# A change to a kernel

A Trainium2 kernel in Tile. Each change is traced through the code before it is run; then its result is given, and at the end why.

## The inputs

From the reference program:

~~~python
D_MODEL = 1024
BATCH = 1
SEQ = 1024
DEPTH = 1
HEAD_DIM = 64
DIL_PAIRS = ((128, 1), (512, 4), (2048, 16))
N_DIL_GROUPS = len(DIL_PAIRS)
HEADS_PER_DIL_GROUP = 4
N_DIL_HEADS = N_DIL_GROUPS * HEADS_PER_DIL_GROUP
DIL_WIDTH = N_DIL_HEADS * HEAD_DIM
DIL_OUT_WIDTH = HEADS_PER_DIL_GROUP * HEAD_DIM
N_FOX_HEADS = 8
FOX_WIDTH = N_FOX_HEADS * HEAD_DIM
FOX_BLOCK = 128
N_BRANCHES = 2
D_FF = -(-8 * D_MODEL // (3 * 256)) * 256
RMS_EPS = 1e-6
NEG_INF = -1e30
ATTN_SCALE = HEAD_DIM ** -0.5
IN_COLS = 3 * DIL_WIDTH + 3 * FOX_WIDTH + N_FOX_HEADS + N_BRANCHES * D_MODEL
kernel_name = 'hybrid_dilated_fox_gated_block'
_drawn_inputs = setup_inputs
def setup_inputs(seed: int = 0) -> dict:
    key = jax.random.key(seed)
    ks = jax.random.split(key, 13)
    f32 = jnp.float32
    def dense(k, shape, fan_in, gain=1.0):
        return jax.random.normal(k, shape, f32) * (gain * fan_in ** -0.5)
    return {
        'x': jax.random.normal(ks[0], (BATCH, SEQ, D_MODEL), f32),
        'norm_mix_g': 1.0 + 0.01 * jax.random.normal(ks[1], (DEPTH, D_MODEL), f32),
        'w_in': dense(ks[2], (DEPTH, D_MODEL, IN_COLS), D_MODEL),
        'b_fgt': jax.random.uniform(ks[3], (DEPTH, N_FOX_HEADS), f32, 1.0, 4.0),
        'b_gate': 0.01 * jax.random.normal(ks[4], (DEPTH, N_BRANCHES * D_MODEL), f32),
        'w_dil_out': dense(ks[5], (DEPTH, DIL_OUT_WIDTH, D_MODEL), DIL_OUT_WIDTH),
        'w_fox_out': dense(ks[6], (DEPTH, FOX_WIDTH, D_MODEL), FOX_WIDTH),
        'w_out': dense(ks[7], (DEPTH, D_MODEL, D_MODEL), D_MODEL),
        'norm_ffn_g': 1.0 + 0.01 * jax.random.normal(ks[8], (DEPTH, D_MODEL), f32),
        'w_ffn_in': dense(ks[9], (DEPTH, D_MODEL, 2 * D_FF), D_MODEL),
        'w_ffn_down': dense(ks[10], (DEPTH, D_FF, D_MODEL), D_FF),
        'norm_final_g': 1.0 + 0.01 * jax.random.normal(ks[11], (D_MODEL,), f32),
    }
def setup_inputs(seed=0):
    import zlib
    import numpy as np
    out = dict(_drawn_inputs(seed))
    spreads = {}
    factors = {'norm_mix_g': 8.0, 'b_gate': 30.178, 'norm_ffn_g': 34.111, 'norm_final_g': 31.996}
    for name, (base, spread) in spreads.items():
        noise = np.random.default_rng([zlib.crc32(name.encode()), seed]).standard_normal(out[name].shape)
        drawn = base * np.exp(spread * noise) if base else spread * noise
        out[name] = __import__('jax').numpy.asarray(drawn.astype(out[name].dtype))
    for name, factor in factors.items():
        out[name] = (out[name] * factor).astype(out[name].dtype)
    return out
~~~

## The kernel

This version passes the check below. Parts that the changes do not touch are left out, as marked.

~~~python
from contextlib import ExitStack
import concourse.bass as bass
import concourse.tile as tile
from concourse import bass_isa, mybir
from concourse.masks import make_identity
from concourse._compat import with_exitstack
F32 = mybir.dt.float32
F32R = mybir.dt.float32r
I32 = mybir.dt.int32
AF = mybir.ActivationFunctionType
ALU = mybir.AluOpType
PSUM = bass.MemoryType.PSUM
P = 128
D = 1024
S = 1024
KT = D // P
NT = S // P
HALF = 512
DH = 64
SCALE = DH ** -0.5
EPS = 1e-6
DIL_W = 768
FOX_W = 512
# ... lines 24 to 26 left out
DFF = 2816
NFF = DFF // P
NEG = -1e30
BIG = 1e33
SLOPES = [2.0 ** (-8.0 * k / 12.0) for k in range(1, 13)]
class Pair:
    def __init__(self, hi, lo):
        self.hi, self.lo = hi, lo
    def __getitem__(self, idx):
        return Pair(self.hi[idx], self.lo[idx])
# ... lines 37 to 53 left out
):
# ... lines 55 to 57 left out
    def pool_of(name, bufs, side="left"):
        return tc.tile_pool(name=name, bufs=bufs, side=side, reuse_waits="tile")
    wpool = ctx.enter_context(tc.tile_pool(name="wpool", bufs=2))
    cpool = ctx.enter_context(tc.tile_pool(name="cpool", bufs=1))
    small = ctx.enter_context(tc.tile_pool(name="small", bufs=4))
    right = ctx.enter_context(tc.tile_pool(name="right", bufs=1, side="right")).tile([P, 88], F32, name="right")
# ... lines 64 to 66 left out
    psd = ctx.enter_context(tc.tile_pool(name="psd", bufs=6, space=PSUM))
    psf = ctx.enter_context(tc.tile_pool(name="psf", bufs=2, space=PSUM))
    dpool = ctx.enter_context(tc.tile_pool(name="dpool", bufs=1, space=bass.MemoryType.DRAM))
    o_dram = dpool.tile([6, P, S], F32, name="o_dram")
    uid = [0]
    def nm(s):
        uid[0] += 1
        return f"{s}_{uid[0]}"
    def pd():
        return psd.tile([P, HALF], F32, tag="d", name=nm("pd"))
    def split(hi, lo, src):
        nc.scalar.activation(out=hi, in_=src, func=AF.Copy)
        return nc.vector.tensor_tensor(out=lo, in0=src, in1=hi.bitcast(F32), op=ALU.subtract)
    def mm3(psum, w, m, start, stop):
        nc.tensor.matmul(psum, w.hi, m.hi, start=start, stop=False)
        nc.tensor.matmul(psum, w.hi, m.lo, start=False, stop=False)
        last_mm[0] = nc.tensor.matmul(psum, w.lo, m.hi, start=False, stop=stop)
    last_mm = [None]
    last_w = [None]
    def load_w(src, kt, n, tag="w", bufs=2, pool=None, chunk=None, rpool=None, rbufs=2, shared=0, between=None):
        pool = pool or wpool
        row = -(-n // P) * P
        hi = pool.tile([P, kt, row], F32R, tag=tag + "h", name=nm("wh"), bufs=bufs)
        lo = pool.tile([P, kt, row], F32R, tag=tag + "l", name=nm("wl"), bufs=bufs)
        chunk = chunk or n
        for c0 in range(0, n, chunk):
            cs = slice(c0, min(n, c0 + chunk))
            own = rpool and c0 >= shared
            raw = (rpool if own else wpool).tile([P, kt, cs.stop - c0], F32, tag="wr", name=nm("wr"),
                                                 bufs=rbufs if own else 2)
            last_w[0] = nc.sync.dma_start(out=raw[:], in_=src[:, cs].rearrange("(k p) c -> p k c", p=P))
            if between and c0 == chunk:
                between()
# ... lines 100 to 102 left out
    ident = cpool.tile([P, P], F32, name="ident")
    make_identity(nc, ident[:])
    ones = cpool.tile([P, P], F32, name="ones")
    epst = cpool.tile([P, 1], F32, name="epst")
    nc.gpsimd.memset(epst[:], EPS)
    def load_gain(pool, g):
        t = pool.tile([P, D], F32, tag="gain", name=nm("gain"), bufs=1)
        nc.scalar.dma_start(out=t[:], in_=g.broadcast_to([P, D]))
        return t
    def rstd(ss, by_sqrt):
        def tiny(n):
            return small.tile([P, 1], F32, tag=n, name=nm(n))
# ... lines 115 to 126 left out
        nc.vector.tensor_scalar(out=t2[:], in0=t2[:], scalar1=-0.5, scalar2=1.5,
                                op0=ALU.mult, op1=ALU.add)
        nc.vector.tensor_scalar(out=r[:], in0=y[:], scalar1=t2[:, 0:1], scalar2=None, op0=ALU.mult)
        return r
    def norm_transpose(xt, gain, hT, col, pool, by_sqrt, bufs=2):
        hn = pool.tile([P, D], F32, tag="hn", name=nm("hn"), bufs=bufs)
        ss = small.tile([P, 1], F32, tag="ss", name=nm("ss"))
# ... lines 134 to 137 left out
        for k0 in range(0, KT, 4):
            pt = psf.tile([P, HALF], F32, tag="f", name=nm("pt"))
            for k in range(4):
                nc.tensor.transpose(pt[:, k * P:(k + 1) * P], hn[:, (k0 + k) * P:(k0 + k + 1) * P],
                                    ident[:])
            p4 = pt[:].rearrange("p (k t) -> p k t", k=4)
            split(hT.hi[:, k0:k0 + 4, col:col + P], hT.lo[:, k0:k0 + 4, col:col + P], p4)
    def projT1(w, h2, evac, hh):
        pt = pd()
        for k in range(KT):
            mm3(pt[:], w[:, k], h2[hh][:, k], k == 0, k == KT - 1)
        evac(hh, pt)
    def projT(w, h2, evac, kt=KT):
        pt = [pd(), pd()]
        for k in range(kt):
            for hh in range(2):
                m = h2[hh][:, k]
                nc.tensor.matmul(pt[hh][:], w.hi[:, k], m.hi, start=(k == 0), stop=False)
                nc.tensor.matmul(pt[hh][:], w.hi[:, k], m.lo, start=False, stop=False)
            for hh in range(2):
                m = h2[hh][:, k]
                nc.tensor.matmul(pt[hh][:], w.lo[:, k], m.hi, start=False, stop=(k == kt - 1))
        for hh in range(2):
            evac(hh, pt[hh])
    hT_t = hpool.tile([P, 2, KT, S], F32R, name="hT_t")
    hT_all = Pair(hT_t[:, 0], hT_t[:, 1])
    hT = [hT_all[:, :, hh * HALF:(hh + 1) * HALF] for hh in range(2)]
    g_dram = dpool.tile([2 * KT, P, S], F32, name="g_dram")
    fqk_dram = dpool.tile([2, 4, P, S], F32, name="fqk_dram")
    vf_dram = dpool.tile([NT, P, FOX_W], F32, name="vf_dram")
    dqk_dram = dpool.tile([2, 3, 2, P, S], F32, name="dqk_dram")
    vd_dram = dpool.tile([3, NT, P, 256], F32, name="vd_dram")
    STR = ((1, 4, 8), (1, 8, 8))
    def view(t, r):
        return t.rearrange("p (i r) -> p r i", r=r)
    def ahead(pool, c0, dst, dl=1, sc=1.0):
        pf = [psf.tile([P, HALF], F32, tag="f", name=nm("pf")) for _ in range(2)]
        w = load_w(w_in[:, c0:c0 + P], KT, P)
        for hh in range(2):
            for k in range(KT):
                mm3(pf[hh][:], w[:, k], hT[hh][:, k], k == 0, k == KT - 1)
        n = HALF // dl
        st = pool.tile([P, dl, S // dl], F32, tag="fst", name=nm("fst"), bufs=2)
        for hh in range(2):
            nc.scalar.activation(out=st[:, :, hh * n:(hh + 1) * n], in_=view(pf[hh][:], dl), func=AF.Copy, scale=sc)
        nc.scalar.dma_start(out=dst, in_=st[:].rearrange("p r i -> p (r i)"))
    def dil_cols(u, g, a):
        return a * DIL_W + g * 256 + u * P
    TWOS = [[(0, g, a) for g in range(2)] for a in range(2)]
    BESIDE = [(0, 2, 0), (0, 2, 1)] + [(1, g, a) for g in range(3) for a in range(2)]
    B11, B21 = hT[0][:, :4], hT[0][:, 4:]
    B12, B22 = hT[1][:, :4], hT[1][:, 4:]
    def raw_w(src):
        t = wpool.tile([P, KT, P], F32, tag="wr", name=nm("wr"), bufs=2)
        nc.sync.dma_start(out=t[:], in_=src.rearrange("(k p) c -> p k c", p=P))
        return t
    def pair_of(raw, k=KT, pool=None, tag="w", bufs=2):
        pool = pool or wpool
        w = Pair(pool.tile([P, k, P], F32R, tag=tag + "h", name=nm("wh"), bufs=bufs),
                 pool.tile([P, k, P], F32R, tag=tag + "l", name=nm("wl"), bufs=bufs))
        split(w.hi[:], w.lo[:], raw)
        return w
    def left_side(pool, rg, ru, bufs):
        g1, g2, u1, u2 = rg[:, :4], rg[:, 4:], ru[:, :4], ru[:, 4:]
        A1 = pair_of(rg[:])
        s12 = pool.tile([P, KT, P], F32, tag="s", name=nm("s12"), bufs=2)
        nc.gpsimd.tensor_tensor(out=s12[:, :4], in0=u1, in1=u2, op=ALU.add)
        nc.gpsimd.tensor_tensor(out=s12[:, 4:], in0=s12[:, :4], in1=g1, op=ALU.subtract)
        S12 = pair_of(s12[:], KT, pool, "s12", bufs)
        s34 = pool.tile([P, KT, P], F32, tag="s", name=nm("s34"), bufs=2)
        nc.gpsimd.tensor_tensor(out=s34[:, :4], in0=g1, in1=u1, op=ALU.subtract)
        nc.gpsimd.tensor_tensor(out=s34[:, 4:], in0=g2, in1=s12[:, 4:], op=ALU.subtract)
        S34 = pair_of(s34[:], KT, pool, "s34", 1)
        return A1, S12, S34, pair_of(u2, 4, pool, "a22", 2)
    def prod(bank, a, b, first=False):
        for k in range(4):
            w, m = a[:, k], b[:, k]
            for n, (p, q) in enumerate(((w.hi, m.hi), (w.hi, m.lo), (w.lo, m.hi))):
                last_mm[0] = nc.tensor.matmul(bank[:], p, q, start=first and k == 0 and n == 0,
                                              stop=k == 3 and n == 2, skip_group_check=True)
    def projections(pool, T, c, dst, dls, sc):
# ... lines 219 to 221 left out
        o1, o2 = [pool.tile([P, dl, S // dl], F32, tag="qo", name=nm("qo"), bufs=3) for dl in dls]
        n1, n2 = [HALF // dl for dl in dls]
        cc, v2, v3 = [pool.tile([P, HALF], F32, tag=n, name=nm(n), bufs=1) for n in ("cc", "v2", "v3")]
        def copy(out, bank, r=1):
            nc.scalar.activation(out=out, in_=view(bank[:], r), func=AF.Copy, scale=sc)
        def join(out, bank, other, r=1):
            p, q = view(bank[:], r), view(other[:], r)
            if sc == 1.0:
                nc.vector.tensor_tensor(out=out, in0=p, in1=q, op=ALU.add)
            else:
                nc.vector.scalar_tensor_tensor(out=out, in0=p, scalar=sc, in1=q, op0=ALU.mult, op1=ALU.add)
# ... lines 233 to 246 left out
        join(o1[:, :, n1:], b3, v2, dls[0])
        for o, d in zip((o2, o1), dst[::-1]):
            nc.gpsimd.dma_start(out=d, in_=o[:].rearrange("p r i -> p (r i)"))
    LAG = 3
# ... lines 251 to 254 left out
    def finish(pool, po, den, o):
        dn = pool.tile([P, HALF], F32, tag="den", name=nm("den"), bufs=1)
        rn = pool.tile([P, HALF], F32, tag="rc", name=nm("rc"), bufs=1)
        nc.scalar.activation(out=rn[:], in_=den[:], func=AF.Ln)
        nc.scalar.activation(out=rn[:], in_=rn[:], func=AF.Exp, scale=-1.0)
        nc.vector.tensor_tensor(out=dn[:], in0=den[:], in1=rn[:], op=ALU.mult)
        nc.vector.scalar_tensor_tensor(out=dn[:], in0=dn[:], scalar=2.0, in1=rn[:],
                                       op0=ALU.subtract, op1=ALU.mult)
        nc.vector.scalar_tensor_tensor(out=o, in0=po[:], scalar=-1.0, in1=dn[:],
                                       op0=ALU.mult, op1=ALU.mult)
    def turns(ops):
        done = []
        for two in zip(*ops[::-1]):
            for o, a, b in two:
                def mm():
                    return nc.tensor.matmul(o, a, b, start=True, stop=True)
                if len(done) < 2:
                    done.append(mm())
                else:
                    with tc.issue_after(done[0].ins), tc.issue_after(done[1].ins):
                        mm()
    lf = cpool.tile([P, NT, 8], F32, name="lf")
    negc = cpool.tile([P, NT, 8], F32, name="negc")
    with pool_of("foxv", 2) as vpool:
        xts = []
        def load_x():
            i = len(xts)
            if i < NT:
                xts.append(vpool.tile([P, D], F32, tag="xt", name=nm("xt"), bufs=4))
                nc.sync.dma_start(out=xts[i][:], in_=x[i * P:(i + 1) * P, :])
# ... lines 285 to 287 left out
        bg = cpool.tile([P, 16], F32, name="bg")
        bf = cpool.tile([P, 8], F32, name="bf")
# ... lines 290 to 295 left out
        def values(i):
            hh, c = divmod(i * P, HALF)
            st = vpool.tile([P, FOX_W], F32, tag="vst", name=nm("vst"), bufs=2)
            n = 256 if i < 2 else FOX_W
            for c0 in range(0, FOX_W, n):
                pv = pd()
                for k in range(KT):
                    mm3(pv[:, :n], hT[hh][:, k, c:c + P], wv[:, k, c0:c0 + n], k == 0, k == KT - 1)
                nc.vector.tensor_copy(st[:, c0:c0 + n], pv[:, :n])
            nc.gpsimd.dma_start(out=vf_dram[i], in_=st[:])
# ... lines 306 to 312 left out
    with pool_of("comb1", 1) as tpool:
        hl = tpool.tile([P, 2, 4, 4, HALF], F32R, name="tT1")
        T1, T2, T3, T4 = T = [Pair(hl[:, 0, i], hl[:, 1, i]) for i in range(4)]
        def form(k0):
            ks = slice(k0, k0 + 2)
            f1, f2, f3, f4 = [wpool.tile([P, 2, HALF], F32, tag=t, name=nm("f"), bufs=2)
                              for t in ("wh", "wh", "wl", "wl")]
            def vec(out, p, q, op=ALU.subtract):
                nc.vector.tensor_tensor(out=out[:], in0=p[:], in1=q[:], op=op)
            def back(out, b):
                vec(out, b.hi[:, ks].bitcast(F32), b.lo[:, ks].bitcast(F32), ALU.add)
            def keep(t, f):
                split(t.hi[:, ks], t.lo[:, ks], f[:])
# ... lines 326 to 337 left out
        with pool_of("dilv", 1) as vpool:
            w12 = Pair(*[vpool.tile([P, KT, 512], F32R, name=nm("wv"), bufs=1) for _ in range(2)])
            w0 = Pair(*[vpool.tile([P, KT, 264], F32R, name=nm("wv"), bufs=1) for _ in range(2)])
            for w, cols in ((w0, [(2 * DIL_W, 128, 0), (2 * DIL_W + 128, 128, 128), (FGT0, 8, 256)]),
                            (w12, [(2 * DIL_W + 256 + i * P, P, i * P) for i in range(4)])):
                for c0, n, at in cols:
                    raw = wpool.tile([P, KT, n], F32, tag="wr" if n == P else "wf", name=nm("wr"), bufs=2 if n == P else 1)
                    nc.sync.dma_start(out=raw[:], in_=w_in[:, c0:c0 + n].rearrange("(k p) c -> p k c", p=P))
                    last = split(w.hi[:, :, at:at + n], w.lo[:, :, at:at + n], raw[:])
            for g0, w, n in ((0, w0, 264), (1, w12, 512)):
                for tt in range(NT):
                    pv = pd()
                    for k in range(KT):
                        st = hT_all[:, k, tt * P:(tt + 1) * P] if g0 == 0 else hT_all[:, k, tt::8]
                        mm3(pv[:, :n], st, w[:, k, :n], k == 0, k == KT - 1)
                    st = vpool.tile([P, 512], F32, tag="vst", name=nm("vst"), bufs=2)
                    m = n // 256 * 256
                    nc.scalar.activation(out=st[:, :m], in_=pv[:, :m], func=AF.Copy)
                    if g0 == 0:
                        nc.vector.tensor_tensor(out=lf[:, tt, :], in0=pv[:, 256:264], in1=bf[:], op=ALU.add)
                        nc.scalar.dma_start(out=vd_dram[0, tt], in_=st[:, :m])
                    else:
                        nc.scalar.dma_start(out=vd_dram[1:3, tt].rearrange("g p c -> p g c"),
                                            in_=st[:].rearrange("p (g c) -> p g c", g=2))
            with tc.issue_after(last.ins):
                form(0)
                form(2)
        def decay(cums):
            upper = cums.tile([P, P], F32, name="upper", bufs=1)
# ... lines 367 to 369 left out
            az = cums.tile([P, NT * 8], F32, name="az", bufs=1)
            u = cums.tile([P, NT * 8], F32, name="u", bufs=1)
            t1 = cums.tile([P, NT * 8], F32, name="t1", bufs=1)
            z = lf[:].rearrange("p a b -> p (a b)")
            nc.vector.tensor_scalar(out=t1[:], in0=z, scalar1=-1.0, scalar2=None, op0=ALU.mult)
            nc.vector.tensor_tensor(out=az[:], in0=z, in1=t1[:], op=ALU.min)
            nc.scalar.activation(out=az[:], in_=az[:], func=AF.Exp)
            nc.vector.tensor_scalar(out=u[:], in0=az[:], scalar1=1.0, scalar2=None, op0=ALU.add)
            nc.vector.tensor_scalar(out=t1[:], in0=u[:], scalar1=-1.0, scalar2=None, op0=ALU.add)
            nc.vector.tensor_tensor(out=az[:], in0=az[:], in1=t1[:], op=ALU.subtract)
            nc.vector.reciprocal(out=t1[:], in_=u[:])
# ... lines 381 to 385 left out
            pc = pd()
            nc.tensor.matmul(pc[:, 0:64], upper[:], z, start=True, stop=True)
            nc.tensor.matmul(pc[:, 64:128], ones[:], z, start=True, stop=True)
            tot = cums.tile([P, NT, 8], F32, name="tot", bufs=1)
            nc.vector.tensor_copy(tot[:], pc[:, 64:128].rearrange("p (a b) -> p a b", a=NT))
            for i in range(1, NT - 1):
                nc.vector.tensor_tensor(out=tot[:, i, :], in0=tot[:, i, :], in1=tot[:, i - 1, :], op=ALU.add)
            nc.vector.tensor_scalar(out=negc[:, 0, :], in0=pc[:, 0:8], scalar1=-1.0, scalar2=None,
                                    op0=ALU.mult)
            nc.vector.scalar_tensor_tensor(out=negc[:, 1:, :],
# ... lines 396 to 409 left out
    R0 = fpool.tile([P, 256], F32, name="R0", bufs=1)
    R1 = fpool.tile([P, 2, 256], F32, name="R1", bufs=1)
    R2 = fpool.tile([P, P], F32, name="R2", bufs=1)
    with pool_of("dilm", 1) as mpool:
        ri = mpool.tile([P, 256], I32, name="ri", bufs=1)
        nc.gpsimd.iota(out=ri[:], pattern=[[1, 256]], base=0, channel_multiplier=-1)
        nc.vector.tensor_copy(R0[:], ri[:])
        nc.vector.tensor_scalar(out=R2[:], in0=R0[:, :P], scalar1=8.0, scalar2=None, op0=ALU.mult)
        nc.gpsimd.affine_select(out=R0[:], in_=R0[:], compare_op=ALU.is_ge, fill=BIG, base=0,
                                pattern=[[1, 256]], channel_multiplier=-1)
        nc.gpsimd.affine_select(out=R0[:], in_=R0[:], compare_op=ALU.is_ge, fill=BIG, base=P,
                                pattern=[[-1, 256]], channel_multiplier=1)
        nc.gpsimd.affine_select(out=R2[:], in_=R2[:], compare_op=ALU.is_ge, fill=BIG, base=0,
                                pattern=[[1, P]], channel_multiplier=-1)
        odd = mpool.tile([P, P], I32, name="odd", bufs=1)
        oddf = mpool.tile([P, P], F32, name="oddf", bufs=1)
        nc.vector.tensor_scalar(out=odd[:], in0=ri[:, :P], scalar1=1, scalar2=None, op0=ALU.bitwise_and)
        nc.vector.tensor_copy(oddf[:], odd[:])
        nc.vector.scalar_tensor_tensor(out=R2[:], in0=oddf[:], scalar=BIG, in1=R2[:],
                                       op0=ALU.mult, op1=ALU.add)
        r1 = mpool.tile([P, 2, 256], I32, name="r1", bufs=1)
        nc.gpsimd.iota(out=r1[:], pattern=[[-1, 2], [1, 256]], base=0, channel_multiplier=-2)
        nc.vector.tensor_copy(R1[:], r1[:])
        nc.gpsimd.affine_select(out=R1[:], in_=R1[:], compare_op=ALU.is_ge, fill=BIG, base=0,
                                pattern=[[-1, 2], [1, 256]], channel_multiplier=-2)
        nc.gpsimd.affine_select(out=R1[:], in_=R1[:], compare_op=ALU.is_ge, fill=BIG, base=P,
                                pattern=[[1, 2], [-1, 256]], channel_multiplier=2)
    with pool_of("fox", 1) as spool:
        vf = spool.tile([P, NT, 4, 2, DH], F32, name="vf", bufs=1)
        nc.gpsimd.dma_start(out=vf[:].rearrange("p t a b d -> p t (a b d)"), in_=vf_dram.rearrange("t p c -> p t c"))
        def fox_qk(pool, ql, pr):
            qx = [pool.tile([P, S], F32R, tag=f"qx{e}", name=nm("qx"), bufs=1) for e in range(2)]
            kx = [pool.tile([P, S], F32R, tag=f"kx{e}", name=nm("kx"), bufs=1) for e in range(2)]
            for a, xs, sc in ((0, qx, SCALE), (1, kx, 1.0)):
                for e in range(2):
                    raw = pool.tile([P, S], F32, tag="qraw", name=nm("qraw"), bufs=2)
                    for at in half:
                        nc.sync.dma_start(out=raw[at, :], in_=fqk_dram[a, pr, half[e], :])
                    nc.scalar.activation(out=xs[e][:], in_=raw[:], func=AF.Copy, scale=sc)
                    rows = half[e] if a == 0 else half[1 - e]
                    hi = xs[e][rows, :].bitcast(F32)
                    if a == 0:
                        nc.vector.scalar_tensor_tensor(out=ql[e][rows, :], in0=raw[rows, :], scalar=sc, in1=hi,
                                                       op0=ALU.mult, op1=ALU.subtract)
                    else:
                        nc.vector.tensor_tensor(out=xs[e][rows, :], in0=raw[rows, :], in1=hi, op=ALU.subtract)
            return qx, ql, kx
        def fox_scores(pool, qk, h, b):
            qx, ql, kx = qk
            e = h % 2
            nj = 4 * b + 4
            width = [HALF - P * max(0, j - 4 * b) for j in range(nj)]
            off = [sum(width[:j]) for j in range(nj + 1)]
            L = pool.tile([P, off[nj]], F32, tag=f"L{b}", name=nm("L"), bufs=2)
            Mx = pool.tile([P, HALF], F32, tag="Mx", name=nm("Mx"), bufs=4)
            for j in range(nj):
                n = max(width[j], 256)
                qs = slice((b + 1) * HALF - n, (b + 1) * HALF)
                pt = pd()
                kj = kx[e][:, j * P:(j + 1) * P]
                nc.tensor.matmul(pt[:, HALF - n:], kj, qx[e][:, qs], start=True, stop=False)
                nc.tensor.matmul(pt[:, HALF - n:], kj, ql[e][:, qs], start=False, stop=True)
                Lj = L[:, off[j]:off[j + 1]]
                c0 = HALF - width[j]
                nc.scalar.activation(out=Lj, in_=pt[:, c0:], func=AF.Identity,
                                     bias=negc[:, j, h:h + 1])
                if j >= 4 * b:
                    nc.gpsimd.affine_select(out=Lj[:, :P], in_=Lj[:, :P], compare_op=ALU.is_ge,
                                            fill=NEG, base=0, pattern=[[1, P]], channel_multiplier=-1)
                if j == 0:
                    if b == 0:
                        nc.vector.tensor_copy(Mx[:, :P], Lj[:, :P])
                else:
                    prev = L[:, c0:HALF] if j == 1 else Mx[:, c0:]
                    nc.vector.tensor_tensor(out=Mx[:, c0:], in0=prev, in1=Lj, op=ALU.max)
            nc.gpsimd.partition_all_reduce(Mx[:], Mx[:], P, bass_isa.ReduceOp.max)
            return L, Mx, width, off
        def fox_exp(sc, b):
            L, Mx, width, off = sc
            nj = 4 * b + 4
            runs = [(j, j + 2) for j in range(0, 4 * b, 2)] + [(j, j + 1) for j in range(4 * b, nj)]
            for j0, j1 in runs:
                Lr = L[:, off[j0]:off[j1]]
                n = j1 - j0
                c0 = HALF - width[j0]
                if n == 1:
                    nc.vector.tensor_tensor(out=Lr, in0=Lr, in1=Mx[:, c0:], op=ALU.subtract)
                else:
                    L3 = Lr.rearrange("p (a c) -> p a c", a=n)
                    nc.vector.tensor_tensor(out=L3, in0=L3,
                                            in1=Mx[:].unsqueeze(1).broadcast_to([P, n, HALF]),
                                            op=ALU.subtract)
                nc.scalar.activation(out=Lr, in_=Lr, func=AF.Exp)
            for j in range(1, nj):
                c0 = HALF - width[j]
                if j == 1 and c0:
                    nc.vector.tensor_copy(Mx[:, :c0], L[:, :c0])
                prev = L[:, c0:HALF] if j == 1 else Mx[:, c0:]
                nc.vector.tensor_tensor(out=Mx[:, c0:], in0=prev, in1=L[:, off[j]:off[j + 1]], op=ALU.add)
        def fox_values(pool, scs, pr, b):
            nj = 4 * b + 4
            for sc in scs:
                fox_exp(sc, b)
            po, den = pd(), pd()
            for j in range(nj - 1, -1, -1):
                for e in (1, 0):
                    L, _, width, off = scs[e]
                    nc.tensor.matmul(po[half[e], HALF - width[j]:], vf[:, j, pr, e], L[:, off[j]:off[j + 1]],
                                     start=(j == nj - 1), stop=(j == 0), skip_group_check=True)
            for e in (1, 0):
                nc.tensor.matmul(den[half[e], :], ones[:, :64], scs[e][1][:], start=True, stop=True)
            o = pool.tile([P, HALF], F32, tag="o", name=nm("o"), bufs=2)
            finish(pool, po, den, o[:])
            nc.gpsimd.dma_start(out=o_dram[2 + pr, :, b * HALF:(b + 1) * HALF], in_=o[:])
        with pool_of("foxa", 2) as apool:
            pend = None
            ql = [apool.tile([P, S], F32R, name=f"ql{e}", bufs=1) for e in range(2)]
            for e in range(2):
                nc.gpsimd.memset(ql[e][half[1 - e], :].bitcast(F32), 0.0)
            for pr in range(4):
                qk = fox_qk(apool, ql, pr)
                for b in range(2):
                    unit = [fox_scores(apool, qk, 2 * pr + e, b) for e in range(2)], pr, b
                    if pend:
                        fox_values(apool, *pend)
                    pend = unit
            fox_values(apool, *pend)
    for u, g, a in BESIDE:
        ahead(fpool, dil_cols(u, g, a), dqk_dram[u, g, a], STR[a][g], (SCALE, 1.0)[a])
    with pool_of("dil", 1) as spool:
        vd = spool.tile([P, 3, NT, 2, 2, DH], F32, name="vd", bufs=1)
        for g in range(3):
            nc.gpsimd.dma_start(out=vd[:, g].rearrange("p t a b d -> p t (a b d)"),
                                in_=vd_dram[g].rearrange("t p c -> p t c"))
        def dil_qk(pool, u):
            qk = [[None, None] for _ in range(3)]
            for g in range(3):
                for a in range(2):
                    qk[g][a] = pool.tile([P, STR[a][g], S // STR[a][g]], F32, tag=f"qk{g}{a}", name=nm("dqk"), bufs=1)
                    nc.sync.dma_start(out=qk[g][a][:].rearrange("p r i -> p (r i)"), in_=dqk_dram[u, g, a])
            return qk
        def dil_scores(pool, qk, u, b):
            L0, L1, L2, Mx = [[pool.tile([P] + d, F32, tag=n, name=nm(n), bufs=bufs) for e in range(2)]
                              for n, d, bufs in (("L0", [NT, P], 3), ("L1", [2, 2, 256], 3),
                                                 ("L2", [4, P], 3), ("Mx", [HALF], 4))]
            def rows(g, a, e):
                return qk[g][a][half[e]]
            for jj in range(2):
                pts = [pd(), pd()]
                ms = [P if j < NT - 1 else 64 for j in range(4 * jj, 4 * jj + 4)]
                turns([[(pts[e][:, i * P:i * P + m], rows(0, 1, e)[:, 0, j * P:(j + 1) * P],
                         rows(0, 0, e)[:, 0, j * P + b:j * P + 2 * m:2])
                        for i, (j, m) in enumerate(zip(range(4 * jj, NT), ms))] for e in range(2)])
                for e in range(2):
                    for a, m, w in ((0, 4, P),) if jj == 0 else ((0, 3, P), (3, 1, 64)):
                        nc.vector.scalar_tensor_tensor(
                            out=L0[e][:, 4 * jj + a:4 * jj + a + m, :w], scalar=-SLOPES[2 * u + e],
                            in0=R0[:, b:2 * w:2].unsqueeze(1).broadcast_to([P, m, w]),
                            in1=pts[e][:, a * P:a * P + m * w].rearrange("p (a c) -> p a c", a=m),
                            op0=ALU.mult, op1=ALU.add)
            pts = [pd(), pd()]
            turns([[(pts[e][:, i * P:(i + 1) * P], rows(2, 1, e)[:, b + 2 * i], rows(2, 0, e)[:, b + 2 * i])
                    for i in range(4)] for e in range(2)])
            for e in range(2):
                nc.vector.scalar_tensor_tensor(
                    out=L2[e][:], in0=R2[:].unsqueeze(1).broadcast_to([P, 4, P]), scalar=-SLOPES[8 + 2 * u + e],
                    in1=pts[e][:].rearrange("p (a c) -> p a c", a=4), op0=ALU.mult, op1=ALU.add)
            for r2 in range(2):
                r = b + 2 * r2
                pts = [pd(), pd()]
                turns([[(pts[e][:, kb * 256:kb * 256 + 256], rows(1, 1, e)[:, r + 4 * kb], rows(1, 0, e)[:, r])
                        for kb in range(2)] for e in range(2)])
                for e in range(2):
                    nc.vector.scalar_tensor_tensor(
                        out=L1[e][:, r2], in0=R1[:], scalar=-4.0 * SLOPES[4 + 2 * u + e],
                        in1=pts[e][:].rearrange("p (k i) -> p k i", k=2), op0=ALU.mult, op1=ALU.add)
            scs = list(zip(L0, L1, L2, Mx))
            for sc in scs:
                over_keys(sc, ALU.max)
                nc.gpsimd.partition_all_reduce(sc[3][:], sc[3][:], P, bass_isa.ReduceOp.max)
            return scs
        def by_query(Mx):
            return (Mx[:].rearrange("p (a c) -> p a c", a=NT), Mx[:].rearrange("p (i r) -> p r i", r=2),
                    Mx[:].rearrange("p (m c) -> p c m", c=4))
        def over_keys(sc, op):
            L0, L1, L2, Mx = sc
            M0, M1, M2 = by_query(Mx)
            nc.vector.tensor_copy(M0[:, 0], L0[:, 0, :64])
            nc.vector.tensor_tensor(out=M0[:, 1:], in0=L0[:, 1:, :64], in1=L0[:, :NT - 1, 64:], op=op)
            nc.vector.tensor_tensor(out=M2, in0=M2, in1=L2[:], op=op)
            for kb in range(2):
                nc.vector.tensor_tensor(out=M1, in0=M1, in1=L1[:, :, kb], op=op)
        def dil_exp(sc):
            L0, L1, L2, Mx = sc
            M0, M1, M2 = by_query(Mx)
            nc.vector.tensor_tensor(out=L0[:, :, :64], in0=L0[:, :, :64], in1=M0, op=ALU.subtract)
            nc.vector.tensor_tensor(out=L0[:, :NT - 1, 64:], in0=L0[:, :NT - 1, 64:], in1=M0[:, 1:],
                                    op=ALU.subtract)
            nc.scalar.activation(out=L0[:, :NT - 1], in_=L0[:, :NT - 1], func=AF.Exp)
            nc.scalar.activation(out=L0[:, NT - 1, :64], in_=L0[:, NT - 1, :64], func=AF.Exp)
            nc.vector.tensor_tensor(out=L2[:], in0=L2[:], in1=M2, op=ALU.subtract)
            nc.scalar.activation(out=L2[:], in_=L2[:], func=AF.Exp)
            for kb in range(2):
                nc.vector.tensor_tensor(out=L1[:, :, kb], in0=L1[:, :, kb], in1=M1, op=ALU.subtract)
            nc.scalar.activation(out=L1[:], in_=L1[:], func=AF.Exp)
            over_keys(sc, ALU.add)
        def dil_values(pool, scs, u, b, o):
            for sc in scs:
                dil_exp(sc)
            po, den = pd(), pd()
            todo = []
            for e in (1, 0):
                L0, L1, L2, _ = scs[e]
                p0, p1, p2 = po[half[e], :], *[po[half[e], :].rearrange(*v, **n) for *v, n in (
                    ("p (i r) -> p r i", dict(r=2)), ("p (m c) -> p c m", dict(c=4)))]
                one = [(p1[:, r2], 1, b + 2 * r2 + 4 * kb, L1[:, r2, kb]) for r2 in range(2) for kb in range(2)]
                one += [(p2[:, c2], 2, b + 2 * c2, L2[:, c2]) for c2 in range(4)]
                for j in range(NT):
                    m = P if j < NT - 1 else 64
                    one.append((p0[:, j * 64:j * 64 + m], 0, j, L0[:, j, :m]))
                todo.append(one)
            n = len(todo[0])
            for i in range(n):
                for e, one in zip((1, 0), todo):
                    dst, g, tt, src = one[i]
                    nc.tensor.matmul(dst, vd[:, g, tt, u, e], src, start=(i == 0), stop=(i == n - 1),
                                     skip_group_check=True)
            for e in (1, 0):
                nc.tensor.matmul(den[half[e], :], ones[:, :64], scs[e][3][:], start=True, stop=True)
            finish(pool, po, den, o[:, b::2])
            if b == 1:
                nc.gpsimd.dma_start(out=o_dram[u], in_=o[:])
        with pool_of("dila", 1) as apool:
            pend = None
            for u in range(2):
                qk = dil_qk(apool, u)
                o = apool.tile([P, S], F32, tag="o", name=nm("o"), bufs=1)
                for b in range(2):
                    unit = dil_scores(apool, qk, u, b), u, b, o
                    if pend:
                        dil_values(apool, *pend)
                    pend = unit
            dil_values(apool, *pend)
    for br, dt in merge_order:
        n = br * KT + dt
        ahead(fpool, GATE0 + n * P, g_dram[n])
    f_ctx.__exit__(None, None, None)
    with pool_of("gates", 2) as mpool:
        def land():
            return mpool.tile([P, S], F32, tag="land", name=nm("land"), bufs=4)
        ohl = {}
        def load_o(br, c0, n):
            o = Pair(mpool.tile([P, n, S], F32R, name=nm("oh"), bufs=1),
                     mpool.tile([P, n, S], F32R, name=nm("ol"), bufs=1))
            for c in range(n):
                raw = land()
                nc.gpsimd.dma_start(out=raw[:], in_=o_dram[c0 + c])
                split(o.hi[:, c], o.lo[:, c], raw[:])
            ohl[br] = o
        def merge(br, dt):
            gt = land()
            nc.sync.dma_start(out=gt[:], in_=g_dram[br * KT + dt])
            nc.scalar.activation(out=gt[:], in_=gt[:], func=AF.Sigmoid,
                                 bias=bg[:, br * 8 + dt:br * 8 + dt + 1])
            if br == 1:
                ms[dt] = mpool.tile([P, S], F32, tag="m", name=nm("m"), bufs=LAG + 2)
            def evac(hh, pt):
                hs = slice(hh * HALF, (hh + 1) * HALF)
                m, g = ms[dt][:, hs], gt[:, hs]
                if br == 1:
                    nc.vector.tensor_tensor(out=m, in0=pt[:], in1=g, op=ALU.mult)
                else:
                    nc.vector.tensor_tensor(out=g, in0=pt[:], in1=g, op=ALU.mult)
                    nc.vector.tensor_tensor(out=m, in0=m, in1=g, op=ALU.add)
                    split(hT[hh].hi[:, dt], hT[hh].lo[:, dt], m)
            wsrc, kt = ((w_dil_out, 2), (w_fox_out, 4))[br]
            w = load_w(wsrc[:, dt * P:(dt + 1) * P], kt, P)
            projT(w, [ohl[br][:, :, hh * HALF:(hh + 1) * HALF] for hh in range(2)], evac, kt)
        load_o(1, 2, 4)
        ms = {}
        for n, (br, dt) in enumerate(merge_order):
            merge(br, dt)
            if n == 0:
                load_o(0, 0, 2)
    x1_dram = dpool.tile([NT, P, D], F32, name="x1_dram")
    x_ctx = pool_of("xpool", 1, side="right")
    x1 = x_ctx.__enter__().tile([P, NT, D], F32, name="x1")
    with pool_of("wout", 2) as mpool:
        gain2 = load_gain(mpool, norm_ffn_g)
        for c0 in range(0, D, HALF):
            ws = []
            for hh in range(2):
                pts = [pd() for _ in range(4)]
                def mms(t, k):
                    mm3(pts[t][:], hT[hh][:, k, t * P:(t + 1) * P], ws[k // 2][:, k % 2], k == 0, k == KT - 1)
                def take(t):
                    xs = x1[:, 4 * hh + t, c0:c0 + HALF]
                    nc.vector.tensor_tensor(out=xs, in0=pts[t][:], in1=xs, op=ALU.add)
                    if c0 > 0:
                        nc.scalar.dma_start(out=x1_dram[4 * hh + t], in_=x1[:, 4 * hh + t, :])
                        norm_transpose(x1[:, 4 * hh + t, :], gain2, hT[hh], t * P, mpool, True, 4)
                if hh == 0:
                    for k in range(KT):
                        if k % 2 == 0:
                            src = w_out[k * P:(k + 2) * P, c0:c0 + HALF]
                            ws.append(load_w(src, 2, HALF) if k < 4 else
                                      load_w(src, 2, HALF, tag="wo", pool=mpool))
                            if c0 == 0:
                                with tc.issue_after(last_w[0].ins):
                                    nc.sync.dma_start(out=x1[:, k:k + 2, :], in_=x[k * P:(k + 2) * P, :].rearrange(
                                        "(t p) d -> p t d", p=P))
                        for t in range(4):
                            mms(t, k)
                    for t in range(4):
                        take(t)
                else:
                    for t in range(4):
                        for k in range(KT):
                            mms(t, k)
                        take(t)
    x_ctx.__exit__(None, None, None)
    a_dram = dpool.tile([NFF, P, S], F32, name="a_dram")
    t_ctx = pool_of("comb", 1)
    tT = t_ctx.__enter__().tile([P, 2, 3, 4, HALF], F32R, name="tT")
    T2, T3, T4 = [Pair(tT[:, 0, i], tT[:, 1, i]) for i in range(3)]
    T1 = B12
    def from_bank(out, bank, other, op=ALU.add):
        nc.vector.tensor_tensor(out=out, in0=bank[:], in1=other[:], op=op)
    PLAIN = 2
    k_ctx = pool_of("keep", 1, side="right")
    f1 = k_ctx.__enter__().tile([P, 4, HALF], F32, name="f1")
    with pool_of("first", 2) as fpool:
        def plain(j):
            sg = [fpool.tile([P, HALF], F32, tag="sg", name=nm("sg")) for _ in range(2)]
            a = fpool.tile([P, S], F32, tag="a", name=nm("a"))
            def evac_g(hh, pt):
                nc.scalar.activation(out=sg[hh][:], in_=pt[:], func=AF.Sigmoid)
                nc.vector.tensor_tensor(out=sg[hh][:], in0=pt[:], in1=sg[hh][:], op=ALU.mult)
            def evac_u(hh, pt):
                nc.vector.tensor_tensor(out=a[:, hh * HALF:(hh + 1) * HALF], in0=pt[:], in1=sg[hh][:],
                                        op=ALU.mult)
            wg, wu = [load_w(w_ffn_in[:, c:c + P], KT, P) for c in (j * P, DFF + j * P)]
            if j == 0:
                for hh in range(2):
                    projT1(wg, hT, evac_g, hh)
                    projT1(wu, hT, evac_u, hh)
            else:
                projT(wg, hT, evac_g)
                projT(wu, hT, evac_u)
            nc.sync.dma_start(out=a_dram[j], in_=a[:])
        f2, f3, f4 = [fpool.tile([P, 4, HALF], F32, name=nm("f"), bufs=1) for _ in range(3)]
        def vec(out, p, q, op=ALU.subtract):
            nc.vector.tensor_tensor(out=out[:], in0=p[:], in1=q[:], op=op)
        def back(out, b):
            vec(out, b.hi.bitcast(F32), b.lo.bitcast(F32), ALU.add)
        plain(0)
        back(f3, B11)
        back(f2, B12)
        back(f4, B22)
        vec(f1, f2, f3)
        vec(f2, f4, f2)
        split(T3.hi, T3.lo, f2[:])
        vec(f4, f4, f1)
        split(T2.hi, T2.lo, f4[:])
        back(f3, B21)
# ... lines 775 to 779 left out
    with pool_of("up", 1) as fpool:
        def tmp(n):
            return fpool.tile([P, HALF], F32, tag=n, name=nm(n), bufs=1)
        def up(j):
            A1, S12, S34, A22 = left_side(fpool, *[raw_w(w_ffn_in[:, c:c + P]) for c in (j * P, DFF + j * P)], 2)
            b1, b2, b3 = pd(), pd(), pd()
            a = fpool.tile([P, S], F32, tag="a", name=nm("a"), bufs=2)
# ... lines 787 to 808 left out
        for j in range(PLAIN, NFF):
            up(j)
    k_ctx.__exit__(None, None, None)
    t_ctx.__exit__(None, None, None)
    h_ctx.__exit__(None, None, None)
    groups, at = [], 0
    for n in (1, 1, 2, 3, 3, 2, 3, 3, 4):
        groups.append(list(range(at, at + n)))
        at += n
    with pool_of("down", 1) as fpool:
        acc = fpool.tile([P, NT, D], F32, name="acc", bufs=1)
        for gi, grp in enumerate(groups):
# ... lines 821 to 824 left out
            for j in grp:
                for to, src, tag in ((ats, a_dram[j], "at"), (ws, w_ffn_down[j * P:(j + 1) * P, :], "wd")):
                    to.append(load_w(src, 1, D) if gi == 0 else
                              load_w(src, 1, D, tag=tag, bufs=7, pool=fpool, rbufs=2 if gi == 1 else 3,
                                     rpool=wpool if gi == 1 else fpool))
            for t in range(NT):
                sq = [None, None]
                if last:
                    xf = fpool.tile([P, D], F32, tag="xf", name=nm("xf"), bufs=3)
                if gi == 3:
                    xr = fpool.tile([P, D], F32, tag="xf", name=nm("xr"), bufs=3)
                    nc.gpsimd.dma_start(out=xr[:], in_=x1_dram[t])
                for ch in range(2):
# ... lines 838 to 846 left out
                    if last:
                        sq[ch] = small.tile([P, 1], F32, tag="sq", name=nm("sq"))
# ... lines 849 to 852 left out
                if last:
                    ss = small.tile([P, 1], F32, tag="ss", name=nm("ss"))
# ... lines 855 to 857 left out
                    for ch in range(2):
# ... lines 859 to 861 left out
                        else:
                            nc.vector.tensor_scalar(out=xf[:, cs], in0=xf[:, cs], scalar1=r[:, 0:1],
                                                    scalar2=None, op0=ALU.mult)
                        (nc.scalar, nc.sync)[ch].dma_start(out=out[t * P:(t + 1) * P, cs], in_=xf[:, cs])
_INS = ['x', 'norm_mix_g', 'w_in', 'b_fgt', 'b_gate', 'w_dil_out', 'w_fox_out', 'w_out',
        'norm_ffn_g', 'w_ffn_in', 'w_ffn_down', 'norm_final_g']
_OUTS = [((1, 1024, 1024), 'float32')]
def kernel(**inputs):
# ... lines 870 to 876 left out
    for name in _INS:
        a = _np.ascontiguousarray(inputs[name])
        arrays[f"in_{name}_dram"] = a
        args.append(nc.dram_tensor(f"in_{name}_dram", a.shape, _mybir.dt.from_np(a.dtype), kind="ExternalInput").ap())
    for i, (shape, dtype) in enumerate(_OUTS):
        dt = _mybir.dt.from_np(_np.dtype(dtype))
        args.append(nc.dram_tensor(f"out_{i}_dram", shape, dt, kind="ExternalOutput").ap())
# ... lines 884 to 889 left out
~~~

## The check

Each version is built for the chip and then run in the instruction-level simulator with its race detector on. The run must end, and the outputs must be finite and agree with the reference within bounds. A version can fail by a data race, a semaphore race, a deadlock, NaN or inf, wrong values, a read of memory that it has not written, or a refusal by the build. The simulator fills memory that was never written with NaN and refuses most reads of bytes that still belong to an earlier tile. Tile gives a tile its slot at its first write; tiles of one tag take their slots in the order in which the code first writes them, while other ready work may be reordered; a deadlock over slots is found when the kernel is built.

## Change 1, to the kernel above

~~~diff
--- before.py
+++ after.py
@@ -537,10 +537,14 @@
     for u, g, a in BESIDE:
         ahead(fpool, dil_cols(u, g, a), dqk_dram[u, g, a], STR[a][g], (SCALE, 1.0)[a])
     with pool_of("dil", 1) as spool:
-        vd = spool.tile([P, 3, NT, 2, 2, DH], F32, name="vd", bufs=1)
-        for g in range(3):
-            nc.gpsimd.dma_start(out=vd[:, g].rearrange("p t a b d -> p t (a b d)"),
+        vd = [None, None, None]
+        def load_vd(pool, g):
+            vd[g] = pool.tile([P, NT, 2, 2, DH], F32, name="vd", bufs=1)
+            nc.gpsimd.dma_start(out=vd[g][:].rearrange("p t a b d -> p t (a b d)"),
                                 in_=vd_dram[g].rearrange("t p c -> p t c"))
+        load_vd(spool, 0)
+        load_vd(spool, 1)
+        load_vd(spool, 2)
         def dil_qk(pool, u):
             qk = [[None, None] for _ in range(3)]
             for g in range(3):
@@ -632,7 +636,7 @@
             for i in range(n):
                 for e, one in zip((1, 0), todo):
                     dst, g, tt, src = one[i]
-                    nc.tensor.matmul(dst, vd[:, g, tt, u, e], src, start=(i == 0), stop=(i == n - 1),
+                    nc.tensor.matmul(dst, vd[g][:, tt, u, e], src, start=(i == 0), stop=(i == n - 1),
                                      skip_group_check=True)
             for e in (1, 0):
                 nc.tensor.matmul(den[half[e], :], ones[:, :64], scs[e][3][:], start=True, stop=True)
@@ -645,7 +649,8 @@
                 qk = dil_qk(apool, u)
                 o = apool.tile([P, S], F32, tag="o", name=nm("o"), bufs=1)
                 for b in range(2):
-                    unit = dil_scores(apool, qk, u, b), u, b, o
+                    scs = dil_scores(apool, qk, u, b)
+                    unit = scs, u, b, o
                     if pend:
                         dil_values(apool, *pend)
                     pend = unit
~~~

### Trace

1. Hunks in order.
 - Hunk 1, first part: `vd`, one tile `[P, 3, NT, 2, 2, DH]` in pool `dil`, becomes a Python list of three. `load_vd(pool, g)` makes a tile `[P, NT, 2, 2, DH]` with `name="vd", bufs=1` and no tag, then issues one gpsimd DMA from `vd_dram[g]`.
 - Hunk 1, second part: three calls, `load_vd(spool, 0)`, `load_vd(spool, 1)`, `load_vd(spool, 2)`.
 - Hunk 2: the stationary operand of the value matmuls goes from `vd[:, g, tt, u, e]` to `vd[g][:, tt, u, e]`.
 - Hunk 3: `scs = dil_scores(...)` is given a name, and `unit = scs, u, b, o` follows.

2. Shapes of the DMA. Each new tile holds 8·2·2·64 = 2048 fp32 per partition, which is 8192 bytes. `vd[g][:].rearrange("p t a b d -> p t (a b d)")` is `[128, 8, 256]`. The source `vd_dram[g]` is `[NT, P, 256]`, rearranged to `[128, 8, 256]`. The shapes agree, and each partition receives for every `t` the 256 columns that it received before. The dtype is F32 on both sides, so no cast occurs. The old tile took 24576 bytes. Three separate slots would take the same, and one shared slot would take 8192, so space does not grow in either case.

3. Indexing of the matmul operand. `vd[g]` is a Python list lookup with `g` in {0, 1, 2}, taken from the tuples in `one`. `[:, tt, u, e]` on `[P, NT, 2, 2, DH]` gives `[128, 64]`, as before. For `g = 1`, `tt = b + 2 * r2 + 4 * kb` has a maximum of 1 + 2 + 4 = 7. For `g = 2`, `tt = b + 2 * c2` has a maximum of 1 + 6 = 7. For `g = 0`, `tt = j` reaches 7. All are in bounds. The output `po[half[e], :]` and the moving operands are unchanged, so the bank and the start/stop flags are too. This closes.

4. Hunk 3. The tuple holds the same four objects, and `dil_values(apool, *pend)` unpacks them as `scs, u, b, o`. Later code of this block reads no other `scs` at this level, because the one inside `dil_scores` is local to it. The instruction order is unchanged.

5. How many slots do the three tiles have? Tiles of one tag share `bufs` slots, and a tile given no tag takes a default tag from its name. Which name applies here: the explicit `name=`, or something unique to each call? The kernel offers a test.
 - `w12 = Pair(*[vpool.tile([P, KT, 512], F32R, name=nm("wv"), bufs=1) for _ in range(2)])` creates two tiles on one source line that must be live together, with `bufs=1`, no tag, and names made unique by `nm`.
 - `f2, f3, f4 = [fpool.tile([P, 4, HALF], F32, name=nm("f"), bufs=1) for _ in range(3)]` does the same for three tiles. `vec(f1, f2, f3)` followed by `vec(f2, f4, f2)` needs all three live at once.
 - `ql` uses `name=f"ql{e}"`, again distinct.

 A default tag that followed the source line would give these groups one slot each and could not serve them. They work if the default follows the explicit name. In `load_vd` the name is the constant string `"vd"` on every call. The assignment target is also the same expression `vd[g]` on the same line. By either way of deriving the tag, the three tiles have one tag and `bufs=1`, so they share one slot.

6. When is that slot released? The first trip, `load_vd(spool, 0)`, writes `vd[0]` by DMA and takes the only slot. The second trip, `load_vd(spool, 1)`, has its DMA as the first write of `vd[1]`, so it needs that slot. A tile's release depends on all its accessors. The accessors of `vd[0]` are its DMA and every matmul with `g = 0` in `dil_values`. That function runs four times, for (u, b) = (0,0), (0,1), (1,0) and (1,1). The last reader of `vd[0]` is therefore in the final call `dil_values(apool, *pend)`, at u=1, b=1, j=7.

7. Can those readers run before `vd[1]` is written? In the first call the list `one` begins with four `g = 1` entries, then four with `g = 2`, then eight with `g = 0`, so n = 16. At i=0 and e=1 the matmul reads `vd[1][:, 0, 0, 1]` with `start=True`. The first `g = 0` matmul comes at i=8, into the same `po` partitions and bank. Could the scheduler lift the i=8 matmul above i=0? Both write overlapping elements of `po`, a write-after-write dependency that is tracked within the tile, so the order holds. The chain is as follows:
 - the DMA into `vd[1]` waits for the release of `vd[0]`;
 - that release waits for the `g = 0` matmuls;
 - the `g = 0` matmuls wait for the i=0 matmul on `po`;
 - the i=0 matmul waits for the DMA into `vd[1]`.

 This is a cycle, independent of timing or engine choice.

8. Could the old contents simply be overwritten, giving wrong values instead? That would require the slot to be handed to `vd[1]` while `vd[0]` still has readers in the traced program. The pool hands out a slot only after the release of the earlier tile, and releases are generated from the whole trace, which includes the later matmuls. No stale or wrong read can occur first, because the second DMA never obtains its slot. `vd[2]` stands behind `vd[1]` in the same way.

9. Remaining places. `dil_qk`, the L tiles and `Mx` are untouched. The write of `vd_dram` is done by `nc.scalar.dma_start` in the `dilv` block, and the new reads cover the same regions `vd_dram[0..2]`, so the DRAM dependencies are those of the old loop. The left-out parts (form, projections, load_w and the rest) do not touch `vd`.

10. Weighing. The indices, shapes, DMA source and tuple rewrite all close. One fault remains: three tiles that must be live together share the name `"vd"` with `bufs=1`, and the DMA of the second waits on readers that themselves need the second. It is certain on every schedule, and slot deadlocks are found at build time. The one uncertainty is how the default tag is derived, and the kernel's own use of `nm(...)` and `f"ql{e}"` supports sharing by name. The forecast is a deadlock over the `vd` slot, reported when the kernel is built.

Verdict before the run: it deadlocks (chance of passing: 6 in 100).

### Result

The version deadlocked.

~~~text
DeadlockException: Deadlock detected!
Tile vd_3777 (needed by I-3778, InstDMACopy from kernel.py::543) is waiting for a slot of tag 'vd' (without tag= or offset=, a tile's tag is its name) of pool 'dil' (bufs=1); all of that tag's slots are held by vd_3775.
Tile L0_552_3872 (needed by I-3890, InstTensorScalarPtr from kernel.py::569) is waiting for a slot of tag 'L0' of pool 'dila' (bufs=3); all of that tag's slots are held by L0_533_3797, L0_534_3798, L0_551_3871.
Tile L2_556_3876 (needed by I-3916, InstTensorScalarPtr from kernel.py::578) is waiting for a slot of tag 'L2' of pool 'dila' (bufs=3); all of that tag's slots are held by L2_537_3801, L2_538_3802, L2_555_3875.
Tile L1_554_3874 (needed by I-3924, InstTensorScalarPtr from kernel.py::587) is waiting for a slot of tag 'L1' of pool 'dila' (bufs=3); all of that tag's slots are held by L1_535_3799, L1_536_3800, L1_553_3873.
Tile wh_750_5466 (needed by I-5470, InstActivation from kernel.py::78) is waiting for a slot of tag 'wh' of pool 'wpool' (bufs=2); all of that tag's slots are held by wh_732_5380, wh_743_5428.
Tile wr_765_5543 (needed by I-5544, InstDMACopy from kernel.py::97) is waiting for a slot of tag 'wr' of pool 'wpool' (bufs=2); all of that tag's slots are held by wr_752_5468, wr_759_5506.
If the tiles on a line above must be live at the same time, raise bufs= for their tag or give some of them another tag.
  line 889, in kernel: with _tile.TileContext(nc, schedule_with_timeline_sim=True) as tc:
~~~

## Trying a fix

Steps 5 to 7 found this fault: vd_3775 is the tile of `load_vd(spool, 0)`, vd_3777 that of `load_vd(spool, 1)`, and tag 'vd' of pool 'dil' has bufs=1. The L0, L1 and L2 lines stand behind the value matmuls. A repair must give each group its own tag.

~~~diff
--- before.py
+++ after.py
@@ -540,5 +540,5 @@
         vd = [None, None, None]
         def load_vd(pool, g):
-            vd[g] = pool.tile([P, NT, 2, 2, DH], F32, name="vd", bufs=1)
+            vd[g] = pool.tile([P, NT, 2, 2, DH], F32, name=f"vd{g}", bufs=1)
             nc.gpsimd.dma_start(out=vd[g][:].rearrange("p t a b d -> p t (a b d)"),
                                 in_=vd_dram[g].rearrange("t p c -> p t c"))
~~~

The names vd0, vd1 and vd2 become three tags of one slot each, so no load waits for a reader of another group. The three slots take 3 × 8192 = 24576 bytes per partition, exactly what the single old tile took, so pool `dil` does not grow. Shapes, indices and order of the matmuls are unchanged. The remaining risk is a second fault hidden behind the deadlock, which looks small. Chance of passing: 96 in 100.

The patched version passed the check.

The run confirms that with tags vd0, vd1 and vd2 the build ends and the outputs pass the check; the patched version was not run on a chip. The patch cures the fault, keeps the whole split and adds no order. It gives up nothing, and the printed code shows no other such place. "A repair must give each group its own tag" is too strong: `bufs=3` on the shared tag also supplies three slots.

## Why change 1 failed

The deciding rule comes from the message: "without tag= or offset=, a tile's tag is its name". Three calls with one constant name and `bufs=1` therefore share one slot, while `dil_values` reads all three groups in one accumulation. Before the change, one tile `[P, 3, NT, 2, 2, DH]` held the three groups in one slot, and every load wrote its own part of it without waiting for the release of another group's tile.

On a chip. The build stops while the instructions are being ordered, so no program exists and nothing reaches a chip.

The trace in hindsight. Steps 5 to 7 decided it, and they hold. Recounted, the numbers stand: 8·2·2·64 = 2048 fp32 or 8192 bytes, 24576 for three, a largest `tt` of 7, and 4 + 4 + 8 = 16 entries. Step 5 inferred the default tag from the kernel's use of unique names; the message states that rule outright. Step 9's remark that left-out parts "do not touch `vd`" rested on lines not printed, and the result does not depend on it. The trace named no second fault, and the patched version showed none.

To carry over. When one tile is split into several made by a helper called repeatedly, check that each tile that must be live together has its own tag (a distinct name gives one only where no `tag=` or `offset=` is passed), or that `bufs` covers them all. Then trace whether the first reader of a later tile comes before the last reader of the earlier one.
